# A change to a kernel

A Trainium2 kernel in raw Bass. Each change is traced through the code before it is run; then its result is given, and at the end why.

## The inputs

From the reference program:

~~~python
D_MODEL = 1024
BATCH = 1
SEQ = 512
DEPTH = 2
CHUNK = 64
N_MIXERS = 2
N_A = (DEPTH + 1) // 2
N_B = DEPTH // 2
N_HEADS_A = 16
HEAD_DIM_A = D_MODEL // N_HEADS_A
Q_BLOCK = 128
D_RNN = D_MODEL
N_BLOCKS_B = 8
BLOCK_B = D_RNN // N_BLOCKS_B
CONV_B = 4
LRU_C = 8.0
D_FF = 2816
CONV_F = 3
D_PLE = 256
LN_EPS = 1e-5
ALPHA = (2.0 * DEPTH) ** 0.25
BETA = (8.0 * DEPTH) ** -0.25
kernel_name = "fox_rglru_deepnorm_convffn_hybrid"
~~~

The reference program's inputs, by name, type and shape:

~~~text
x: float32 [1, 512, 1024]
p: float32 [2, 1, 512, 256]
a_w_in: float32 [1, 1024, 3088]
a_b_f: float32 [1, 16]
a_w_out: float32 [1, 1024, 1024]
b_w_in: float32 [1, 1024, 2048]
b_conv_w: float32 [1, 4, 1024]
b_conv_b: float32 [1, 1024]
b_w_a: float32 [1, 8, 128, 128]
b_b_a: float32 [1, 8, 128]
b_w_i: float32 [1, 8, 128, 128]
b_b_i: float32 [1, 8, 128]
b_lam: float32 [1, 1024]
b_w_out: float32 [1, 1024, 1024]
f_w_up: float32 [2, 1024, 5632]
f_conv_w: float32 [2, 3, 5632]
f_conv_b: float32 [2, 5632]
f_w_down: float32 [2, 2816, 1024]
ln1_g: float32 [2, 1024]
ln1_b: float32 [2, 1024]
ln2_g: float32 [2, 1024]
ln2_b: float32 [2, 1024]
ple_w: float32 [2, 256, 1024]
ple_gate_w: float32 [2, 1024, 1024]
ple_gate_b: float32 [2, 1024]
~~~

## The kernel

This version passes the check below. Parts that the changes do not touch are left out, as marked.

~~~python
from contextlib import ExitStack
import concourse.bass as bass
from concourse import mybir
F32 = mybir.dt.float32
F32R = mybir.dt.float32r
BF16 = mybir.dt.bfloat16
ALU = mybir.AluOpType
ACT = mybir.ActivationFunctionType
AX_X = mybir.AxisListType.X
P = 128
SEQ = 512
D_MODEL = 1024
DEPTH = 2
HEADS = 16
HEAD_DIM = D_MODEL // HEADS
D_FF = 2816
D_PLE = 256
CONV_F = 3
CONV_B = 4
LN_EPS = 1e-5
ALPHA = (2.0 * DEPTH) ** 0.25
KT = D_MODEL // P
FT = D_FF // P
PAIRS = HEADS // 2
PLE_TILES = D_PLE // P
QT = SEQ // P
UNIT = KT * P
ROW = SEQ * 4
DOWN_LAST = 3
SLOTS = 4
PIECES = 4
TURN_AT = 2
FIRST_AT = (1, 1, 4)
SECOND_AT = (0, 1, 3, 4, 5)
GATES_AT = (1, 4)
GATE_BANK = (4, 0, 5, 1)
NEXT_BANK = (2, 3, 6, 7)
MASKED = -3.0e38
LOG1P_TERMS = [1.0 / (2 * n + 1) for n in range(9)]
COLS = {}
def _columns():
    at = 0
    for layer in range(DEPTH):
        for name, n in (("ln1_g", KT), ("ln1_b", KT), ("ln2_g", KT), ("ln2_b", KT), ("gate_b", KT),
                        ("conv", 2 * FT * (CONV_F + 1))):
            COLS[name, layer] = at
            at += n
    for name, n in (("rg_conv", KT * (CONV_B + 1)), ("rg_ba", KT), ("rg_bi", KT), ("rg_lam", KT)):
        COLS[name] = at
        at += n
    return at
N_COLS = _columns()
class Phase:
    def __init__(self, slots, iters, first, filled, split_lead, used_lead):
        self.slots, self.iters, self.first, self.filled, self.split_lead, self.used_lead = (
            slots, iters, first, filled, split_lead, used_lead)
    def unit(self, i, r):
        return i * len(self.slots) + (self.first + r)
    def fills(self, i, r):
        stages = [s % SLOTS for s in self.slots]
        s = stages[r]
        return i * stages.count(s) + (self.filled[s] + stages[:r + 1].count(s))
    def stage_free(self, i, r):
        return i * len(self.slots) + (self.first + r + 1 + SLOTS - self.split_lead[r])
    def slot_free(self, i, r):
        return i * len(self.slots) + (self.first + r + 1 + SLOTS - self.used_lead[r])
    def done(self, i, r):
        return i * len(self.slots) + (self.first + r + 1 + SLOTS)
def plan():
    ring, apart = [3, 0, 1, 2], [7, 4, 5, 6]
    want = [("qkv", [0, 1, 2], PAIRS)]
    for layer in range(DEPTH):
        if layer:
            want += [("rgx", ring * 2, 1), ("rgg", ring * 2, 1)]
        want += [(f"out{layer}", ring + apart, 1), (f"up{layer}", ring, 2 * FT // 4),
                 (f"down{layer}", ring * (FT // 4) + ring[:FT % 4], 1), (f"ple{layer}", ring[FT % 4:], 1),
                 (f"gate{layer}", ring * 2, 1)]
    phases, first, filled = {}, 0, [0] * SLOTS
    last_split, last_used = [-SLOTS] * SLOTS, [-SLOTS] * SLOTS
    for name, slots, iters in want:
        last_used[SLOTS:] = [first - 1] * SLOTS
        split_lead, used_lead = [10 ** 6] * len(slots), [10 ** 6] * len(slots)
        before, at = list(filled), first
        for _ in range(iters):
            for r, s in enumerate(slots):
                split_lead[r] = min(split_lead[r], at - last_split[s % SLOTS])
                used_lead[r] = min(used_lead[r], at - last_used[s])
                last_split[s % SLOTS] = last_used[s] = at
                filled[s % SLOTS] += 1
                at += 1
        phases[name] = Phase(slots, iters, first, before, split_lead, used_lead)
        first = at
    return phases
def hybrid_trunk_kernel(nc, xT, pT, w_square, w_down, w_forget, b_forget, w_lru, columns, outT):
    phases = plan()
    with ExitStack() as ctx:
        def sem(name):
            return ctx.enter_context(nc.semaphore(name))
        start = (nc.sbuf_base + 63) // 64 * 64
        size = 207 * 1024
        ctx.enter_context(nc.sbuf_tensor("arena", [P, size // 4], F32))
        at = [start]
        def place(name, shape, dt, where=None):
            n = 4 if dt != BF16 else 2
            for k in shape[1:]:
                n *= k
            n = (n + 63) // 64 * 64
            where = at if where is None else where
            t = nc.alloc_sbuf_tensor_at(name, shape, dt, offset=where[0])
            where[0] += n
            assert where[0] <= start + size, name
            return t
        ident = place("ident", [P, P], F32)
        ident_bf = place("ident_bf", [P, P], BF16)
        mask_bf = place("mask_bf", [P, P], BF16)
        waiter = place("waiter", [P, 1], F32)
        norm_stat = place("norm_stat", [P, QT, 16], F32)
        at[0] = (at[0] + ROW - 1) // ROW * ROW
        x = place("x", [P, KT, SEQ], F32)
        x_hi_at = at[0]
        x_hi = place("x_hi", [P, KT, SEQ], F32R)
        mix_lo_at = at[0]
        x_lo = place("x_lo", [P, KT, SEQ], F32R)
        mix_hi = place("mix_hi", [P, KT, SEQ], F32R, [x_hi_at])
# ... lines 125 to 136 left out
        shared = at[0]
        assert x_hi_at % ROW == 0 and tmp_at % ROW == 0 and shared % ROW == 0
        small = [shared + 2 * FT * SEQ * 4]
        cols = place("cols", [P, N_COLS], F32, small)
# ... lines 141 to 154 left out
        k_b = place("k_b", [P, 2, SEQ], F32R, a)
        v_chan = place("v_chan", [P, SEQ], F32, a)
        v_tok = place("v_tok", [P, QT, P], F32, a)
        tri = QT * (QT + 1) // 2 * P
# ... lines 159 to 178 left out
        banks = [ctx.enter_context(nc.psum_tensor(f"bank{n}", [P, SEQ], F32)) for n in range(8)]
        rows_dram = nc.dram_tensor("norm_rows", (DEPTH, 32, P), F32, kind="Internal").ap()
        c_dram = nc.dram_tensor("forget_rows", (HEADS, 2, SEQ), F32, kind="Internal").ap()
# ... lines 182 to 192 left out
        fg_stored, row_loaded = sem("fg_stored"), sem("row_loaded")
        q_read, q_ready, kv_read, k_ready = sem("q_read"), sem("q_ready"), sem("kv_read"), sem("k_ready")
        vt_done, vt_read = sem("vt_done"), sem("vt_read")
        s_done, max_ready, exp_ready, probs_ready = (sem("s_done"), sem("max_ready"), sem("exp_ready"),
                                                     sem("probs_ready"))
        pt_done, pt_read, pv_done = sem("pt_done"), sem("pt_read"), sem("pv_done")
# ... lines 199 to 218 left out
        def low_of(n, t, half):
            return n * 2 * QT + 2 * t + half + 1
        def ln_bank(n, t, half):
            return banks[t + (half if n % 2 == 0 else 1 - half) * QT]
        def four(bank):
            return bank[:].rearrange("p (a n) -> p a n", a=4)
        def block_of(tile, t, half):
            return tile[:, 4 * half:4 * half + 4, t * P:(t + 1) * P]
        def rounds(engine, ph):
            if ph.iters == 1:
                yield 0
            else:
                with engine.Fori(0, ph.iters) as i:
                    yield i
        def one(t, m):
            return t[:, m, :] if isinstance(m, int) else t[:, bass.ds(m, 1), :].rearrange("p a n -> p (a n)")
        @block.sync
        def _(sp):
            for n in range(KT // 4):
                sp.dma_start(x[:, 2 * n:2 * n + 2, :], xT[:, 2 * n:2 * n + 2, :]).then_inc(x_loaded[n], 16)
            def norm_rows(n):
                if n == 0:
                    sp.wait_ge(flat_stored, 16)
                else:
                    sp.wait_ge(norm_ready, n * 2 * QT)
                src = rows_dram[n // 2, (n % 2) * 16:(n % 2) * 16 + 16, :].rearrange("a n -> (a n)")
                sp.dma_start(rows[:].rearrange("p a n -> p (a n)"),
                             src.partition_broadcast(P)).then_inc(rows_loaded, 16)
            square_first = 0
            for name, ph in phases.items():
                base, n, layer = square_first, len(ph.slots), int(name[-1]) if name[-1] in "01" else 0
                for i in rounds(sp, ph):
                    for r, place_at in enumerate(ph.slots):
# ... lines 252 to 254 left out
                        if name.startswith("down") or name.startswith("out"):
                            half, kp = r // (n // 2), r % (n // 2)
                            w, u = (w_down, layer * KT + half * 4) if name.startswith("down") else \
                                (w_square, base + half * 4)
                            src = w[u:u + 4, :, kp * 2 * P:(kp + 1) * 2 * P].rearrange("a p n -> p a n")
                            to = to.rearrange("p (a n) -> p a n", a=4)
                        elif name in ("rgx", "rgg"):
                            src = w_square[base + (r // 2) * 4 + r % 2 + (2 if name == "rgg" else 0)]
                        elif ph.iters == 1:
                            src = w_square[base + r]
                        else:
                            src = w_square[bass.ds(i * n + (base + r), 1), :, :].rearrange("a p n -> (a p) n")
                        sp.dma_start(to, src).then_inc(unit_loaded[s], 16)
# ... lines 268 to 275 left out
                if name == "rgg":
                    square_first += 2 * n
                elif name != "rgx" and not name.startswith("down"):
                    square_first += ph.iters * n
            for m in range(KT):
# ... lines 281 to 284 left out
        def _(pool):
# ... lines 286 to 296 left out
                                   pattern=[[-1, P]], channel_multiplier=1)
            pool.affine_select(out=up_to[:, 0:P], in_=up_to[:, 0:P], compare_op=ALU.is_ge, fill=0.0, base=0,
                               pattern=[[1, P]], channel_multiplier=-1)
            pool.affine_select(out=mask_bf[:], in_=mask_bf[:], compare_op=ALU.is_ge, fill=MASKED, base=0,
                               pattern=[[-1, P]], channel_multiplier=1)
            pool.drain()
            pool.sem_inc(consts_set, 1)
            for ph in phases.values():
                for i in rounds(pool, ph):
                    for r, place_at in enumerate(ph.slots):
                        s = place_at % SLOTS
                        high, low = (w_hi, w_lo) if place_at < SLOTS else (far_hi, far_lo)
                        pool.wait_ge(unit_loaded[s], ph.fills(i, r) * 16)
                        pool.wait_ge(unit_used, ph.slot_free(i, r))
                        if ph.iters > 1:
                            pool.tensor_tensor(waiter[:], waiter[:], waiter[:], ALU.mult)
                            pool.drain()
                        pool.tensor_scalar(high[:, s, :], stage[:, s, :], 1.0, 0.0, ALU.mult, ALU.add)
                        pool.drain()
                        for c in range(0, UNIT, UNIT // PIECES):
                            to = slice(c, c + UNIT // PIECES)
                            piece = pool.tensor_tensor(low[:, s, to], stage[:, s, to], high[:, s, to].bitcast(F32),
                                                       ALU.subtract)
                        piece.then_inc(unit_split, 1)
        @block.tensor
        def _(pe):
            pe.sem_inc(unit_used, SLOTS)
            def unit_ready(ph, i, r):
                pe.wait_ge(unit_split, ph.done(i, r))
            def three(out, s, c, m_hi, m_lo, first, last):
                pe.matmul(out, w_hi[:, s, c:c + P], m_hi, start=first, stop=False)
                pe.matmul(out, w_hi[:, s, c:c + P], m_lo, start=False, stop=False)
                return pe.matmul(out, w_lo[:, s, c:c + P], m_hi, start=False, stop=last)
            def whole_tile(ph, i, r, bank, hi, lo, beside={}):
                unit_ready(ph, i, r)
                for k in range(KT):
                    if k - 1 in beside:
                        beside[k - 1]()
                    mm = three(banks[bank][:], ph.slots[r] % SLOTS, k * P, hi[:, k, :], lo[:, k, :], k == 0, k == KT - 1)
                mm.then_inc(unit_used, 1)
            def token_three(out, w_at, c, m_hi, m_lo, first, last):
                high, low = (w_hi, w_lo) if w_at < SLOTS else (far_hi, far_lo)
                wide_hi = high[:, w_at % SLOTS, :].rearrange("p (a b n) -> p a b n", a=4, b=2)[:, :, c, :]
                wide_lo = low[:, w_at % SLOTS, :].rearrange("p (a b n) -> p a b n", a=4, b=2)[:, :, c, :]
                pe.matmul(four(out), m_hi, wide_hi, start=first, stop=False)
                pe.matmul(four(out), m_hi, wide_lo, start=False, stop=False)
                return pe.matmul(four(out), m_lo, wide_hi, start=False, stop=last)
            def turn_tile(n, t, half):
                pe.wait_ge(norm_ready, low_of(n, t, half))
                for a in range(4):
                    mm = pe.transpose(ln_bank(n, t, half)[:, a * P:(a + 1) * P],
                                      x[:, 4 * half + a, t * P:(t + 1) * P], ident[:])
                mm.then_inc(turn_done, 1)
            def turn_block(m, bank):
                for t in range(QT):
                    mm = pe.transpose(banks[bank][:, t * P:(t + 1) * P], x[:, m, t * P:(t + 1) * P], ident[:])
                mm.then_inc(block_turned, 1)
            pe.wait_ge(fg_w_loaded, 32)
            for k in range(KT):
                if k % 2 == 0:
                    pe.wait_ge(x_loaded[k // 2], 16)
                mm = pe.matmul(banks[5][0:HEADS, :], wf[:, k, :], x[:, k, :], start=(k == 0), stop=(k == KT - 1))
            mm.then_inc(fg_done, 1)
            def turn_forget():
                pe.wait_ge(consts_set, 1)
                pe.wait_ge(fg_chan, 1)
                for t in range(QT):
                    mm = pe.transpose(banks[6][:, t * HEADS:(t + 1) * HEADS], z_chan[:, t * P:(t + 1) * P],
                                      ident[0:HEADS, 0:HEADS])
                mm.then_inc(fg_turned, 1)
            def sum_forget():
                pe.wait_ge(fg_steps, 1)
                for t in range(QT):
                    mm = pe.matmul(banks[7][0:HEADS, t * P:SEQ], fg[:, 5, t * HEADS:(t + 1) * HEADS],
                                   up_to[:, 0:SEQ - t * P], start=(t == 0), stop=(t == QT - 1),
                                   skip_group_check=True)
                mm.then_inc(fg_summed, 1)
            qkv = phases["qkv"]
            S_AT = [(3, 384), (4, 0), (3, 0), (2, 0)]
            def project(j, r, bank, beside={}):
                whole_tile(qkv, j, r, bank, in_hi, in_lo, beside)
            def scores(j, h):
                pe.wait_ge(exp_ready, j * 8 + (h * 4 + 1))
                if h == 0:
                    pe.wait_ge(q_ready, j + 1)
                    pe.wait_ge(k_ready, j + 1)
                    pe.wait_ge(row_loaded, j * 16 + 16)
                for t in (3, 2, 0, 1):
                    bank, c = S_AT[t]
                    w = (t + 1) * P
                    pe.matmul(banks[bank][:, c:c + w], q_a[0:HEAD_DIM + 2, h, t * P:(t + 1) * P],
                              k_a[0:HEAD_DIM + 2, h, 0:w], start=True, stop=False, skip_group_check=True)
                    pe.matmul(banks[bank][:, c:c + w], q_b[:, h, t * P:(t + 1) * P], k_b[:, h, 0:w],
                              start=False, stop=False, skip_group_check=True)
                    mm = pe.matmul(banks[bank][:, c + w - P:c + w], ident_bf[:], mask_bf[:], start=False,
                                   stop=True, skip_group_check=True)
                mm.then_inc(s_done, 1)
            PT_AT = [(5, 0), (6, 0), (5, 0), (5, 256)]
            def turn_probs(j, h, step):
                if step == 0:
                    pe.wait_ge(probs_ready, j * 2 + (h + 1))
                pe.wait_ge(pt_read, j * 6 + (h * 3 + max(step, 1)))
                for kt in ((0,), (1,), (2, 3))[step]:
                    bank, c = PT_AT[kt]
                    for t in range(kt, QT):
                        a0 = (t * (t + 1) // 2 + kt) * P
                        mm = pe.transpose(banks[bank][:, c + (t - kt) * P:c + (t - kt + 1) * P],
                                          probs[:, h, a0:a0 + P], ident[:])
                mm.then_inc(pt_done, 1)
            def sum_values(j, tiles):
                if tiles[0] == 0:
                    pe.wait_ge(vt_read, j + 1)
                for kt in tiles:
                    w, c0 = (QT - kt) * P, sum(QT - t for t in range(kt)) * P
                    pe.wait_ge(pt_read, j * 6 + (3 + min(kt, 2) + 2))
                    for h in range(2):
                        mm = pe.matmul(banks[7][h * HEAD_DIM:(h + 1) * HEAD_DIM, kt * P:SEQ],
                                       v_tok[:, kt, h * HEAD_DIM:(h + 1) * HEAD_DIM], probs_t[:, h, c0:c0 + w],
                                       start=(kt == 0), stop=(kt == QT - 1), skip_group_check=True)
                if tiles[-1] == QT - 1:
                    mm.then_inc(pv_done, 1)
            def turn_values(j):
                pe.wait_ge(kv_read, j * 2 + 2)
                pe.wait_ge(o_read, j + 1)
                for t in range(QT):
                    mm = pe.transpose(banks[7][:, t * P:(t + 1) * P], v_chan[:, t * P:(t + 1) * P], ident[:])
                mm.then_inc(vt_done, 1)
            def head(j, h, at):
                steps = [lambda: turn_probs(j, h, 0), lambda: turn_probs(j, h, 1), lambda: turn_probs(j, h, 2)]
                if h == 1:
                    steps += [lambda: sum_values(j, (0, 1)), lambda: sum_values(j, (2, 3))]
                beside = {}
                for k, step in zip(at, steps):
                    beside.setdefault(k, []).append(step)
                return {k: (lambda todo=todo: [step() for step in todo]) for k, todo in beside.items()}
            def first_block(m):
                if m >= 3:
                    pe.wait_ge(x_tok_ready, m - 2)
                turn_block(m, 2 + m % 3)
            def turn_columns():
                pe.wait_ge(cols_loaded, 16)
                for layer in range(DEPTH):
                    c = COLS["ln1_g", layer]
                    mm = pe.transpose(banks[6][0:32, P + layer * P:2 * P + layer * P], cols[:, c:c + 32], ident[:])
                mm.then_inc(flat_done, 1)
            pe.wait_ge(x_lo_ready, KT)
            project(0, 0, 0, {1: turn_forget})
            project(0, 1, 1, {3: sum_forget, 4: lambda: first_block(0), 5: lambda: first_block(1),
                              6: lambda: first_block(2)})
            pe.wait_ge(q_read, 1)
            project(0, 2, 0, {1: turn_columns, 2: lambda: first_block(3), 3: lambda: first_block(4),
                              4: lambda: first_block(5), 5: lambda: first_block(6), 6: lambda: first_block(7)})
            pe.wait_ge(x_tok_ready, KT)
            pe.wait_ge(flat_read, 1)
            with pe.Fori(1, PAIRS) as j:
                scores(j - 1, 0)
                pe.wait_ge(kv_read, j * 2)
                project(j, 0, 0, {TURN_AT: lambda: turn_values(j - 1)})
                scores(j - 1, 1)
                project(j, 1, 1, head(j - 1, 0, FIRST_AT))
                pe.wait_ge(q_read, j + 1)
                project(j, 2, 0, head(j - 1, 1, SECOND_AT))
            def out_step(layer, half, t, k):
                ph = phases[f"out{layer}"]
                r = half * 4 + k // 2
                return token_three(ln_bank(2 * layer, t, half), ph.slots[r], k % 2, mix_hi[:, k, t * P:(t + 1) * P],
                                   mix_lo[:, k, t * P:(t + 1) * P], k == 0, k == KT - 1)
            def early_out(t, beside):
                for k in range(KT - 1):
                    if k % 2 == 0:
                        unit_ready(phases["out0"], 0, k // 2)
                    if t == 0:
                        pe.wait_ge(mix_lo_ready, k + 1)
                    out_step(0, 0, t, k)
                    if k in beside:
                        beside[k]()
            scores(PAIRS - 1, 0)
            pe.wait_ge(kv_read, PAIRS * 2)
            early_out(0, {TURN_AT: lambda: turn_values(PAIRS - 1)})
            scores(PAIRS - 1, 1)
            early_out(1, head(PAIRS - 1, 0, FIRST_AT))
            pe.wait_ge(exp_ready, PAIRS * 8 + 1)
            early_out(2, head(PAIRS - 1, 1, SECOND_AT))
            def finish_early_out():
                early_out_last = 3
                for k in range(KT - 1):
                    mm = out_step(0, 0, early_out_last, k)
                    if k % 2 == 1:
                        mm.then_inc(unit_used, 1)
                pe.wait_ge(mix_lo_ready, KT)
                for t in range(QT):
                    mm = out_step(0, 0, t, KT - 1)
                    mm.then_inc(sum_done if t < QT - 1 else unit_used, 1)
            def first_half_out():
                for k in range(KT):
                    if k % 2 == 0:
                        unit_ready(phases["out1"], 0, k // 2)
                    pe.wait_ge(mix_lo_ready, KT + max(k + 1, QT if k == 0 else 0))
                    for t in range(QT):
                        mm = out_step(1, 0, t, k)
                        if k == KT - 1 and t < QT - 1:
                            mm.then_inc(sum_done, 1)
                    if k % 2 == 1:
                        mm.then_inc(unit_used, 1)
            def second_half_out(layer, n):
                beside = {(2, 0): (0, 0), (2, 1): (0, 1), (3, 1): (1, 0), (3, 2): (1, 1)}
                for t in range(QT):
                    for k in range(KT):
                        if (t, k) in beside:
                            turn_tile(n, *beside[t, k])
                        if t == 0 and k % 2 == 0:
                            unit_ready(phases[f"out{layer}"], 0, 4 + k // 2)
                        mm = out_step(layer, 1, t, k)
                        if t == QT - 1 and k % 2 == 1:
                            mm.then_inc(unit_used, 1)
                    if t < QT - 1:
                        mm.then_inc(sum_done, 1)
                turn_tile(n, 2, 0)
                turn_tile(n, 2, 1)
                turn_tile(n, 3, 0)
            def square_phase(name, n, at_banks, last_turn, bank_free):
                ph = phases[name]
                def high_step(k, r):
                    c, s = k * P, ph.slots[r] % SLOTS
                    if k == 0:
                        unit_ready(ph, 0, r)
                        bank_free(r)
                    pe.matmul(at_banks[r][:], w_hi[:, s, c:c + P], x_hi[:, k, :], start=(k == 0), stop=False)
                    pe.matmul(at_banks[r][:], w_lo[:, s, c:c + P], x_hi[:, k, :], start=False, stop=False)
                def low_step(k, r):
                    c, s = k * P, ph.slots[r] % SLOTS
                    mm = pe.matmul(at_banks[r][:], w_hi[:, s, c:c + P], x_lo[:, k, :], start=False,
                                   stop=(k == KT - 1))
                    if k == KT - 1:
                        mm.then_inc(unit_used, 1)
                pe.wait_ge(ln_hi, low_of(n, QT - 1, 0))
                for k in range(4):
                    for r in range(3):
                        high_step(k, r)
                    if k == 1 and last_turn is not None:
                        last_turn()
                pe.wait_ge(ln_lo, low_of(n, QT - 1, 0))
                for k in range(4):
                    for r in range(3):
                        low_step(k, r)
                pe.wait_ge(ln_hi, low_of(n, QT - 1, 1))
                pe.wait_ge(ln_lo, low_of(n, QT - 1, 1))
                for r in range(3):
                    for k in range(4, KT):
                        high_step(k, r)
                        low_step(k, r)
                for k in range(KT):
                    high_step(k, 3)
                    low_step(k, 3)
            def up_phase(layer):
                name, n = f"up{layer}", 2 * layer
                ph = phases[name]
                square_phase(name, n, banks[0:4], lambda: turn_tile(n, 3, 1),
                             lambda r: pe.wait_ge(ln_lo, low_of(n, r, 0)))
                with pe.Fori(1, ph.iters) as i:
                    for r in range(4):
                        pe.wait_ge(tile_read[name], i * 4 + (r - 3))
                        whole_tile(ph, i, r, r, x_hi, x_lo)
            def down_step(layer, half, t, k):
                ph = phases[f"down{layer}"]
                r = half * (FT // 2) + k // 2
                return token_three(ln_bank(2 * layer + 1, t, half), ph.slots[r], k % 2, h_hi[:, k, t * P:(t + 1) * P],
                                   h_lo[:, k, t * P:(t + 1) * P], k == 0, k == FT - 1)
            def down_phase(layer, n):
                ph = phases[f"down{layer}"]
                together = FT - 2 * DOWN_LAST
                for half in range(2):
                    for k in range(FT if half == 0 else together):
                        if k % 2 == 0:
                            unit_ready(ph, 0, half * (FT // 2) + k // 2)
                        if half == 0:
                            pe.wait_ge(h_lo_ready, layer * FT + 2 + k + 1)
                        for t in range(QT):
                            mm = down_step(layer, half, t, k)
                            if k == FT - 1 and t < QT - 1:
                                mm.then_inc(sum_done, 1)
                        if k % 2 == 1:
                            mm.then_inc(unit_used, 1)
                beside = {(2, 2): (0, 0), (2, 4): (0, 1)}
                for t in range(QT):
                    for k in range(together, FT):
                        if (t, k - together) in beside:
                            turn_tile(n, *beside[t, k - together])
                        if t == 0 and k % 2 == 0:
                            unit_ready(ph, 0, FT // 2 + k // 2)
                        mm = down_step(layer, 1, t, k)
                        if t == QT - 1 and k % 2 == 1:
                            mm.then_inc(unit_used, 1)
                    if t < QT - 1:
                        mm.then_inc(sum_done, 1)
            def ple_tile(layer, m):
# ... lines 593 to 596 left out
                if m < 4:
                    t, half = m // 2, m % 2
                    pe.wait_ge(x_back, low_of(layer, t, half))
                else:
                    pe.wait_ge(tile_read[f"ple{layer}"], m - 3)
                pe.wait_ge(p_lo_ready, (layer + 1) * 2)
                for k in range(PLE_TILES):
                    mm = three(banks[GATE_BANK[m % 4]][:], ph.slots[r] % SLOTS, (c * 2 + k) * P, p_hi[:, k, :],
                               p_lo[:, k, :], k == 0, k == 1)
                mm.then_inc(emb_done if c < 3 else unit_used, 1)
            def embed_and_turn(layer, n):
                ple_tile(layer, 0)
# ... lines 609 to 619 left out
            def gate_phase(layer, n):
                name = f"gate{layer}"
                square_phase(name, n, [banks[b] for b in GATE_BANK], None,
                             lambda r: pe.wait_ge(tile_read[f"ple{layer}"], 5 + r))
                for r in range(4, 8):
                    pe.wait_ge(tile_read[name], r - 3)
                    beside = {}
                    if layer == 0 and r >= 6:
                        beside = {k: (lambda m=m: next_block(m)) for k, m in zip((1, 3), (2 * r - 12, 2 * r - 11))}
                    whole_tile(phases[name], 0, r, GATE_BANK[r % 4], x_hi, x_lo, beside)
            def next_block(m):
                pe.wait_ge(tile_read["gate0"], m + 1)
                if m == 0:
                    pe.wait_ge(x_back, low_of(0, QT - 1, 1))
                if m >= 4:
                    pe.wait_ge(x_tok_ready, KT + m - 3)
                turn_block(m, NEXT_BANK[m % 4])
            def rest_of_layer(layer):
                if layer == 0:
                    finish_early_out()
                else:
                    first_half_out()
                second_half_out(layer, 2 * layer)
                up_phase(layer)
                down_phase(layer, 2 * layer + 1)
                embed_and_turn(layer, 2 * layer + 1)
                gate_phase(layer, 2 * layer + 1)
            rest_of_layer(0)
            def rg_gate_products(m):
                pe.wait_ge(rg_conv, m + 1)
                if m >= 2:
                    pe.wait_ge(rg_sig, m - 1)
                    pe.wait_ge(rg_input, m - 1)
                bank = 2 + 2 * (m % 2)
                pe.matmul(banks[bank][:], w_ai[:, m, 0:P], conv_x[:, m % 4, :], start=True, stop=True)
                pe.matmul(banks[bank + 1][:], w_ai[:, m, P:2 * P], conv_x[:, m % 4, :], start=True,
                          stop=True).then_inc(rg_gates, 1)
            def rg_tile(name, m, bank, beside={}):
                whole_tile(phases[name], 0, m, bank, in_hi, in_lo, beside)
# ... lines 659 to 674 left out
            for m in range(2, KT):
                if m < 6:
                    pe.wait_ge(rg_sig, KT - 1 if m < 4 else KT)
                    pe.wait_ge(rg_input, KT - 1 if m < 4 else KT)
                else:
                    pe.wait_ge(rg_state, m + 1)
                rg_tile("rgg", m, m)
            rest_of_layer(1)
        @block.vector
        def _(dve):
# ... lines 685 to 700 left out
            def summed(n, layer, half, t):
                ph = phases[f"out{layer}" if n % 2 == 0 else f"down{layer}"]
                if t < QT - 1:
                    dve.wait_ge(sum_done, (n * 2 + half) * (QT - 1) + t + 1)
                else:
                    dve.wait_ge(unit_used, ph.done(0, (half + 1) * len(ph.slots) // 2 - 1))
                bank = ln_bank(n, t, half)
                dve.scalar_tensor_tensor(four(bank), block_of(x, t, half), ALPHA, four(bank), ALU.mult, ALU.add)
                dve.drain()
                dve.bn_stats(norm_stat[:, t, half * 6:half * 6 + 6], bank[:])
                dve.drain()
            def centred(n, t, half):
                bank = ln_bank(n, t, half)
                gain = rows[:, 0, half * SEQ:(half + 1) * SEQ]
                dve.scalar_tensor_tensor(bank[:], bank[:], norm_stat[:, t, 12:13], gain, ALU.subtract, ALU.mult)
                dve.drain()
            def normed(n, t, half):
                bias = rows[:, 1, half * SEQ:(half + 1) * SEQ].rearrange("p (a n) -> p a n", a=4)
                dve.scalar_tensor_tensor(block_of(x, t, half), four(ln_bank(n, t, half)), norm_stat[:, t, 15:16],
                                         bias, ALU.mult, ALU.add).then_inc(norm_ready, 1)
            def norm_low(n, t, half):
                dve.wait_ge(ln_hi, low_of(n, t, half))
                dve.tensor_tensor(block_of(x_lo, t, half), four(ln_bank(n, t, half)),
                                  block_of(x_hi, t, half).bitcast(F32), ALU.subtract).then_inc(ln_lo, 1)
# ... lines 725 to 771 left out
            def queries(j, scored):
# ... lines 773 to 783 left out
                dve.drain()
                dve.sem_inc(q_read, 1)
                dve.tensor_copy(q_b[HEAD_DIM:P, :, :], q_a[0:HEAD_DIM, :, :])
                dve.drain()
                dve.sem_inc(q_ready, 1)
            def keys_low(j):
                dve.wait_ge(kv_read, j * 2 + 1)
                for h in range(2):
                    dve.tensor_tensor(k_b[HEAD_DIM:P, h, :], banks[1][h * HEAD_DIM:(h + 1) * HEAD_DIM, :],
                                      k_a[0:HEAD_DIM, h, :].bitcast(F32), ALU.subtract)
                dve.drain()
                dve.sem_inc(k_ready, 1)
            def maxima(j, h):
                dve.wait_ge(s_done, j * 2 + (h + 1))
                for t, (bank, c) in ((3, (2, 0)), (2, (3, 0)), (0, (3, 384)), (1, (4, 0))):
                    mx = dve.tensor_reduce(stat[:, h, t:t + 1], banks[bank][:, c:c + (t + 1) * P], AX_X, ALU.max,
                                           negate=True)
                    mx.then_inc(max_ready, 1)
            def normalise(j, h):
                dve.wait_ge(exp_ready, j * 8 + (h * 4 + 5))
                dve.reciprocal(stat[:, h, 8:12], stat[:, h, 4:8])
                dve.drain()
                for t in range(QT):
                    a0, w = t * (t + 1) // 2 * P, (t + 1) * P
                    nm = dve.tensor_scalar(probs[:, h, a0:a0 + w], probs[:, h, a0:a0 + w],
                                           stat[:, h, 8 + t:9 + t], None, ALU.mult)
                dve.drain()
                dve.sem_inc(probs_ready, 1)
            def mixed(j):
                dve.wait_ge(mix_hi_ready, j + 1)
                lo = mix_lo[:, bass.ds(j, 1), :].rearrange("p a n -> p (a n)")
                hi = mix_hi[:, bass.ds(j, 1), :].rearrange("p a n -> p (a n)")
                dve.tensor_tensor(lo, banks[7][:], hi.bitcast(F32), ALU.subtract)
                dve.drain()
                dve.sem_inc(mix_lo_ready, 1)
                dve.sem_inc(o_read, 1)
# ... lines 820 to 874 left out
            def embed(layer):
                for k in range(PLE_TILES):
                    dve.wait_ge(p_hi_ready, layer * 2 + k + 1)
                    dve.tensor_tensor(p_lo[:, k, :], p_in[:, k, :], p_hi[:, k, :].bitcast(F32),
                                      ALU.subtract).then_inc(p_lo_ready, 1)
            def gate(layer):
                name = f"gate{layer}"
                last = layer == DEPTH - 1
                with dve.Fori(0, 2) as i:
                    for r in range(4):
# ... lines 885 to 890 left out
                        dve.drain()
                        dve.tensor_tensor(xm if last else gate_bank, gate_bank, xm, ALU.add).then_inc(emb_added, 1)
                        if not last:
                            dve.wait_ge(x_hi_ready, i * 4 + (KT + r + 1))
# ... lines 895 to 899 left out
            def rest_of_layer(layer):
                layer_norm(2 * layer, layer)
                conv_ffn(layer)
                embed(layer)
                layer_norm(2 * layer + 1, layer)
                gate(layer)
            dve.sem_inc(h_lo_ready, 2)
            rest_of_layer(0)
            def rg_convolve(m):
                c = m * (CONV_B + 1) + COLS["rg_conv"]
                dve.wait_ge(rg_first, m + 1)
                for lag in range(1, CONV_B):
                    dve.scalar_tensor_tensor(conv_x[:, m % 4, lag:SEQ], banks[m % 2][:, 0:SEQ - lag],
                                             cols[:, c + CONV_B - 1 - lag:c + CONV_B - lag],
                                             conv_x[:, m % 4, lag:SEQ], ALU.mult, ALU.add)
                    dve.drain()
                dve.sem_inc(rg_conv, 1)
            def rg_gated_input(m):
                dve.wait_ge(rg_sig, m + 1)
                dve.tensor_tensor(drive[:, m % 2, :], banks[3 + 2 * (m % 2)][:], conv_x[:, m % 4, :],
                                  ALU.mult).then_inc(rg_input, 1)
            def rg_scan(m):
                dve.wait_ge(rg_sqrt, m + 1)
                half_t = banks[6 + m % 2][:]
                dve.scalar_tensor_tensor(half_t, decay[:, m % 2, :], 1.0, half_t, ALU.add, ALU.mult)
                dve.drain()
                dve.tensor_tensor(half_t, half_t, drive[:, m % 2, :], ALU.mult)
                dve.drain()
                dve.tensor_tensor_scan(state[:, m, :], decay[:, m % 2, :], half_t, 0.0, ALU.mult,
                                       ALU.add).then_inc(rg_state, 1)
            def rg_output(m):
                dve.wait_ge(rg_gelu, m + 1)
                dve.wait_ge(rg_state, m + 1)
                dve.tensor_tensor(banks[m][:], state[:, m, :], banks[m][:], ALU.mult).then_inc(rg_y, 1)
            def rg_low(m):
                dve.wait_ge(mix_hi_ready, m + 1 + KT)
                dve.tensor_tensor(mix_lo[:, m, :], banks[m][:], mix_hi[:, m, :].bitcast(F32),
                                  ALU.subtract).then_inc(mix_lo_ready, 1)
            for m in range(4):
                rg_convolve(m)
            rg_gated_input(0)
            rg_gated_input(1)
            rg_convolve(4)
            rg_scan(0)
            rg_scan(1)
            rg_convolve(5)
            rg_gated_input(2)
            rg_gated_input(3)
            rg_convolve(6)
            rg_scan(2)
            rg_scan(3)
            rg_gated_input(4)
            rg_gated_input(5)
            rg_convolve(7)
            rg_scan(4)
            rg_scan(5)
            rg_gated_input(6)
            rg_gated_input(7)
            rg_scan(6)
            rg_scan(7)
            for m in range(KT + 1):
                if m < KT:
                    rg_output(m)
                if m > 0:
                    rg_low(m - 1)
            rest_of_layer(1)
        @block.scalar
        def _(act):
            def deviation(n, t):
                act.wait_ge(var_ready, n * QT + t + 1)
                act.activation(norm_stat[:, t, 14:15], norm_stat[:, t, 13:14], ACT.Sqrt,
                               bias=LN_EPS).then_inc(dev_ready, 1)
            def norm_high(n, t, half):
                act.wait_ge(turn_done, low_of(n, t, half))
                act.copy(block_of(x_hi, t, half), four(ln_bank(n, t, half))).then_inc(ln_hi, 1)
            def channel_rows(n, layer, t, half):
                act.wait_ge(ln_lo, low_of(n, t, half))
                act.copy(block_of(x, t, half), four(ln_bank(n, t, half))).then_inc(x_back, 1)
            def token_block(m, bank):
                act.wait_ge(block_turned, m + 1)
                act.copy(x[:, m % KT, :], banks[bank][:]).then_inc(x_tok_ready, 1)
            act.dma_start(wf[:], w_forget).then_inc(fg_w_loaded, 16)
            act.dma_start(bf[:], b_forget).then_inc(fg_w_loaded, 16)
            for n in range(KT // 4, KT // 2):
                act.dma_start(x[:, 2 * n:2 * n + 2, :], xT[:, 2 * n:2 * n + 2, :]).then_inc(x_loaded[n], 16)
            act.dma_start(cols[:], columns).then_inc(cols_loaded, 16)
            for m in range(KT):
                if m % 2 == 0:
                    act.wait_ge(x_loaded[m // 2], 16)
                act.copy(in_hi[:, m, :], x[:, m, :]).then_inc(x_hi_ready, 1)
            act.wait_ge(fg_abs, 1)
            act.activation(fg[:, 1, :], fg[:, 1, :], ACT.Exp, scale=-1.0).then_inc(fg_exp, 1)
            for m in range(3):
                token_block(m, 2 + m % 3)
            act.wait_ge(fg_rows, 1)
            act.dma_start(c_dram, c_rows[:].bitcast(F32)).then_inc(fg_stored, 16)
            act.wait_ge(lam_abs, 1)
            act.activation(lam4[:, 1, :], lam4[:, 1, :], ACT.Exp, scale=-1.0).then_inc(lam_exp, 1)
            act.wait_ge(fg_stored, 16)
            act.wait_ge(cols_loaded, 16)
            def keys(j, scored):
                act.wait_ge(unit_used, phases["qkv"].done(j, 1))
                if scored:
                    act.wait_ge(s_done, j * 2)
                act.dma_start(k_a[HEAD_DIM:HEAD_DIM + 2, :, :].bitcast(F32),
                              c_dram.rearrange("(j h) s n -> j s h n", h=2)[bass.ds(j, 1), :, :, :]
                              .rearrange("a s h n -> (a s) h n")).then_inc(row_loaded, 16)
                for to in (k_a, k_b):
                    for h in range(2):
                        act.copy(to[0:HEAD_DIM, h, :], banks[1][h * HEAD_DIM:(h + 1) * HEAD_DIM, :])
                act.drain()
                act.sem_inc(kv_read, 1)
            def values(j, turned):
                act.wait_ge(unit_used, phases["qkv"].done(j, 2))
                if turned:
                    act.wait_ge(vt_done, j)
                act.copy(v_chan[:], banks[0][:]).then_inc(kv_read, 1)
            def token_values(j):
                act.wait_ge(vt_done, j + 1)
                act.copy(v_tok[:].rearrange("p t c -> p (t c)"), banks[7][:]).then_inc(vt_read, 1)
            def exponentials(j, h, weighed):
                if weighed:
                    act.wait_ge(pt_done, j * 6 - (3 - h * 3))
                for n, (t, (bank, c)) in enumerate(((3, (2, 0)), (2, (3, 0)), (0, (3, 384)), (1, (4, 0)))):
                    act.wait_ge(max_ready, j * 8 + (h * 4 + max(n + 1, 3 if n in (1, 2) else 0)))
                    a0, w = t * (t + 1) // 2 * P, (t + 1) * P
                    act.activation(probs[:, h, a0:a0 + w], banks[bank][:, c:c + w], ACT.Exp,
                                   bias=stat[:, h, t:t + 1], accum_out=stat[:, h, 4 + t:5 + t])
                    act.drain()
                    act.sem_inc(exp_ready, 1)
            def turned_probs(j, h, weighed):
                for step, (bank, a0, w) in enumerate(((5, 0, 512), (6, 512, 384), (5, 896, 384))):
                    act.wait_ge(pt_done, j * 6 + (h * 3 + step + 1))
                    if step == 0 and weighed:
                        act.wait_ge(pv_done, j)
                    act.copy(probs_t[:, h, a0:a0 + w], banks[bank][:, 0:w]).then_inc(pt_read, 1)
            def outputs(j):
                act.wait_ge(pv_done, j + 1)
                act.copy(mix_hi[:, bass.ds(j, 1), :].rearrange("p a n -> p (a n)"), banks[7][:])\
                    .then_inc(mix_hi_ready, 1)
            def attend(j, j_next, project_it, first):
                exponentials(j, 0, not first)
                token_values(j)
                exponentials(j, 1, not first)
                turned_probs(j, 0, not first)
                if project_it:
                    keys(j_next, True)
                turned_probs(j, 1, not first)
                outputs(j)
                if project_it:
                    values(j_next, True)
            act.sem_inc(pt_read, 1)
            act.sem_inc(exp_ready, 1)
            keys(0, False)
            act.wait_ge(flat_done, 1)
            act.copy(flat[:].rearrange("p a n -> p (a n)"), banks[6][0:32, P:P + DEPTH * P]).then_inc(flat_read, 1)
            for m in range(3, KT):
                token_block(m, 2 + m % 3)
            act.wait_ge(flat_read, 1)
            act.dma_start(rows_dram.rearrange("l r n -> r l n"), flat[:]).then_inc(flat_stored, 16)
            values(0, False)
            attend(0, 1, True, True)
            with act.Fori(2, PAIRS) as j:
                attend(j - 1, j, True, False)
            attend(PAIRS - 1, None, False, False)
            def conv_ffn(layer):
                name = f"up{layer}"
                base = COLS["conv", layer]
                with act.Fori(0, FT // 2) as i:
                    for half in range(2):
                        act.wait_ge(unit_used, phases[name].done(i, half * 2 + 1))
                        act.wait_ge(h_lo_ready, i * 2 + (layer * FT + half + 1))
                        for part in (1, 0):
                            r = half * 2 + part
                            c = (i * 4 + r) * (CONV_F + 1) + base
                            act.activation(tmp[:, r, :], banks[r][:], ACT.Identity, bias=cols[:, bass.ds(c + 3, 1)],
                                           scale=cols[:, bass.ds(c + 2, 1)]).then_inc(conv_first, 1)
                        act.wait_ge(conv_done, i * 4 + (layer * 2 * FT + half * 2 + 1))
                        act.activation(tmp[:, half * 2 + 1, :], tmp[:, half * 2 + 1, :],
                                       ACT.Gelu_apprx_tanh).then_inc(gelu_done, 1)
                        act.wait_ge(h_ready, i * 2 + (layer * FT + half + 1))
                        act.copy(h_hi[:, bass.ds(i * 2 + half, 1), :].rearrange("p a n -> p (a n)"),
                                 tmp[:, half * 2, :]).then_inc(h_hi_ready, 1)
            def embedding_input(layer):
                act.wait_ge(unit_used, phases[f"up{layer}"].done(2 * FT // 4 - 1, 3))
                act.wait_ge(h_lo_ready, layer * FT + 2 + FT)
                act.dma_start(p_in[:], pT[layer]).then_inc(p_loaded, 16)
                act.wait_ge(p_loaded, 16 * (layer + 1))
                for k in range(PLE_TILES):
                    act.copy(p_hi[:, k, :], p_in[:, k, :]).then_inc(p_hi_ready, 1)
            def embedding(layer, m):
                if m % 4 < 3:
                    act.wait_ge(emb_done, layer * 6 + m // 4 * 3 + m % 4 + 1)
                else:
                    act.wait_ge(unit_used, phases[f"ple{layer}"].done(0, m // 4))
                act.copy(emb[:, m, :], banks[GATE_BANK[m % 4]][:]).then_inc(tile_read[f"ple{layer}"], 1)
            def gate(layer):
                name = f"gate{layer}"
                for m in range(KT):
                    gate_bank = banks[GATE_BANK[m % 4]][:]
                    c = COLS["gate_b", layer] + m
                    act.wait_ge(unit_used, phases[name].done(0, m))
                    act.activation(gate_bank, gate_bank, ACT.Sigmoid, bias=cols[:, c:c + 1]).then_inc(gated, 1)
                    if layer < DEPTH - 1:
                        act.wait_ge(emb_added, m + 1)
                        act.copy(in_hi[:, m, :], gate_bank).then_inc(x_hi_ready, 1)
                        act.wait_ge(x_lo_ready, KT + m + 1)
                        act.copy(x[:, m, :], gate_bank).then_inc(tile_read[name], 1)
                        if m in (5, 6):
                            for block_at in (2 * m - 10, 2 * m - 9):
                                token_block(KT + block_at, NEXT_BANK[block_at % 4])
            def layer_norm_in(n, layer):
                for t in range(QT):
                    deviation(n, t)
                    norm_high(n, t, 0)
                    norm_high(n, t, 1)
# ... lines 1116 to 1141 left out
            def rest_of_layer(layer):
                layer_norm_in(2 * layer, layer)
                conv_ffn(layer)
                embedding_input(layer)
                layer_norm_out(2 * layer + 1, layer)
                gate(layer)
            rest_of_layer(0)
            act.wait_ge(lam_abs, 2)
            def rg_conv_first(m):
                c = m * (CONV_B + 1) + COLS["rg_conv"]
                act.wait_ge(unit_used, phases["rgx"].done(0, m))
                if m >= 4:
                    act.wait_ge(rg_input, m - 3)
                act.activation(conv_x[:, m % 4, :], banks[m % 2][:], ACT.Identity,
                               bias=cols[:, c + CONV_B:c + CONV_B + 1],
                               scale=cols[:, c + CONV_B - 1:c + CONV_B]).then_inc(rg_first, 1)
            def rg_sigmoids(m):
                c = COLS["rg_ba"] + m
                d = COLS["rg_bi"] + m
                act.wait_ge(rg_gates, m + 1)
                act.activation(gate_r[:, m % 2, :], banks[2 + 2 * (m % 2)][:], ACT.Sigmoid, bias=cols[:, c:c + 1])
                act.activation(banks[3 + 2 * (m % 2)][:], banks[3 + 2 * (m % 2)][:], ACT.Sigmoid,
                               bias=cols[:, d:d + 1])
                act.drain()
                act.sem_inc(rg_sig, 1)
            def rg_decays(m):
                if m >= 2:
                    act.wait_ge(rg_state, m)
                for n in (m, m + 1):
                    act.activation(banks[6 + n % 2][:], gate_r[:, n % 2, :], ACT.Tanh, scale=lam4[:, 5, n:n + 1])
                for n in (m, m + 1):
                    act.activation(decay[:, n % 2, :], gate_r[:, n % 2, :], ACT.Exp, scale=lam4[:, 0, n:n + 1])
                act.drain()
                for n in (m, m + 1):
                    act.activation(banks[6 + n % 2][:], banks[6 + n % 2][:], ACT.Sqrt).then_inc(rg_sqrt, 1)
            def rg_gelu_of(m):
                act.wait_ge(unit_used, phases["rgg"].done(0, m))
                act.activation(banks[m][:], banks[m][:], ACT.Gelu_apprx_tanh).then_inc(rg_gelu, 1)
            def rg_high(m):
                act.wait_ge(rg_y, m + 1)
                act.copy(mix_hi[:, m, :], banks[m][:]).then_inc(mix_hi_ready, 1)
            rg_conv_first(0)
            for m in range(4, KT):
# ... lines 1185 to 1201 left out
def _tiles(w):
    k, n = w.shape[0] // P, w.shape[1] // P
    return w.reshape(k, P, n, P).transpose(2, 1, 0, 3).reshape(n, P, k * P)
def _per_channel(v):
    return v.reshape(-1, P).T
def kernel(**inputs):
# ... lines 1208 to 1214 left out
    def rest(layer):
        up = _tiles(g["f_w_up"][layer])
        out = [up[half * FT + j] for j in range(FT) for half in range(2)]
        ple = _tiles(g["ple_w"][layer])
        out += [np.concatenate([ple[4 * n + c] for c in range(4)], axis=1) for n in range(2)]
        return out + list(_tiles(g["ple_gate_w"][layer]))
# ... lines 1221 to 1247 left out
    ins = [nc.dram_tensor(n, a.shape, F32, kind="ExternalInput").ap() for n, a in arrays.items()]
    out = nc.dram_tensor("outT", (KT, P, SEQ), F32, kind="ExternalOutput").ap()
# ... lines 1250 to 1253 left out
~~~

## The check

Each version is built for the chip and then run in the instruction-level simulator with its race detector on. The run must end, and the outputs must be finite and agree with the reference within bounds. A version can fail by a data race, a semaphore race, a deadlock, NaN or inf, wrong values, a read of memory that it has not written, or a refusal by the build. The simulator fills memory that was never written with NaN and refuses most reads of bytes that still belong to an earlier tile.

## Change 1, to the kernel above

~~~diff
--- before.py
+++ after.py
@@ -30,8 +30,9 @@
 SLOTS = 4
 PIECES = 4
 TURN_AT = 2
-FIRST_AT = (1, 1, 4)
-SECOND_AT = (0, 1, 3, 4, 5)
+FIRST_AT = (1, 1, 5)
+VALUE_BANK = 4
+SECOND_AT = (0, 1, 5, 6, 6)
 GATES_AT = (1, 4)
 GATE_BANK = (4, 0, 5, 1)
 NEXT_BANK = (2, 3, 6, 7)
@@ -384,6 +385,8 @@
                 for t in (3, 2, 0, 1):
                     bank, c = S_AT[t]
                     w = (t + 1) * P
+                    if h == 0 and bank == VALUE_BANK:
+                        pe.wait_ge(kv_read, j * 2 + 2)
                     pe.matmul(banks[bank][:, c:c + w], q_a[0:HEAD_DIM + 2, h, t * P:(t + 1) * P],
                               k_a[0:HEAD_DIM + 2, h, 0:w], start=True, stop=False, skip_group_check=True)
                     pe.matmul(banks[bank][:, c:c + w], q_b[:, h, t * P:(t + 1) * P], k_b[:, h, 0:w],
@@ -454,8 +457,8 @@
                 project(j, 0, 0, {TURN_AT: lambda: turn_values(j - 1)})
                 scores(j - 1, 1)
                 project(j, 1, 1, head(j - 1, 0, FIRST_AT))
-                pe.wait_ge(q_read, j + 1)
-                project(j, 2, 0, head(j - 1, 1, SECOND_AT))
+                pe.wait_ge(exp_ready, j * 8 + 1)
+                project(j, 2, VALUE_BANK, head(j - 1, 1, SECOND_AT))
             def out_step(layer, half, t, k):
                 ph = phases[f"out{layer}"]
                 r = half * 4 + k // 2
@@ -1013,7 +1016,7 @@
                 act.wait_ge(unit_used, phases["qkv"].done(j, 2))
                 if turned:
                     act.wait_ge(vt_done, j)
-                act.copy(v_chan[:], banks[0][:]).then_inc(kv_read, 1)
+                act.copy(v_chan[:], banks[VALUE_BANK if turned else 0][:]).then_inc(kv_read, 1)
             def token_values(j):
                 act.wait_ge(vt_done, j + 1)
                 act.copy(v_tok[:].rearrange("p t c -> p (t c)"), banks[7][:]).then_inc(vt_read, 1)
~~~

### Trace

1. The diff by hunk.
   - Constants: `FIRST_AT` becomes (1, 1, 5), `SECOND_AT` becomes (0, 1, 5, 6, 6), and `VALUE_BANK = 4` is new.
   - `scores`: for h == 0, before the bank 4 tile (t = 1), PE waits `kv_read` >= j*2+2.
   - PE loop: the wait `q_read` >= j+1 goes, `exp_ready` >= j*8+1 comes, and the value projection writes bank 4 instead of bank 0.
   - `values`: the ACT copy reads bank 4 when `turned`, else bank 0.

2. Producer and consumer of the value tile. Pair 0: `project(0, 2, 0, ...)` writes bank 0 and `values(0, False)` reads bank 0. Pairs 1 to 7: `project(j, 2, VALUE_BANK, ...)` writes bank 4. They are read by `attend(j-1, j, True, ...)`, whose `values(j_next, True)` reads bank 4. Pair 1 comes from `attend(0, 1, True, True)`, also `turned`. Banks agree for every pair. The copy waits `unit_used` at `done(j, 2)`, incremented by the last matmul of that projection. An fp32 PSUM read by ACT is legal.

3. Does the value projection overwrite scores still being read? `scores(j-1, 1)` puts t = 1 in bank 4, columns 0..255. Readers are `maxima(j-1, 1)` on DVE and `exponentials(j-1, 1)` on ACT. `exp_ready` starts at 1 and gains 4 per head. After pair j-1, head 1, it is 1 + 8j, exactly the new wait: 9 for j = 1, 33 for j = 4, 57 for j = 7. The last exponential is t = 1 and is followed by `act.drain()`, then the increment. It waited `max_ready` at (j-1)*8+8, so the DVE read of bank 4 is finished too. Bank 4 is free.

4. Do the scores of the next pair overwrite the value tile before ACT has copied it? `scores(j, 0)` writes t = 3 in bank 2, t = 2 and t = 0 in bank 3, then t = 1 in bank 4. Before that the new wait needs `kv_read` >= 2j+2. Each pair gives one increment from `keys` and one from `values`, in ACT order, so 2j+2 is reached only at completion of `values(j)`. For pair 0 the value is 2, for pair 4 it is 10, for pair 7 it is 16. In the loop the argument is j-1, giving 2j. `scores(j, 1)` comes later on PE and needs no wait of its own for this. The same wait separates ACT and PE on the bank, so no collision under the Trainium skill's PSUM page.

5. What did the removed `q_read` wait protect? DVE reads bank 0 in `queries(j)`, and the old value projection wrote bank 0. Now the next writer of bank 0 is `project(j+1, 0, 0)`, or `early_out(0)` after the last pair. Both follow `scores(j, 0)`, which waits `q_ready` >= j+1. In `queries` the printed tail drains, increments `q_read`, copies, drains, then increments `q_ready`. So `q_ready` implies the guarantee of `q_read`. Part of `queries` is left out, but the old `q_read` increment stood for its bank reads. The first trip's `pe.wait_ge(q_read, 1)` remains for bank 0 of pair 0.

6. Bank 1: `project(j+1, 1, 1)` follows `scores(j, 0)`, which waits `k_ready` >= j+1, and `kv_read` is waited too. This is unaffected by the hunk.

7. Could the new `exp_ready` wait deadlock? At that point PE has issued `scores(j-1, 1)` and `head(j-1, 0)`. ACT's `exponentials(j-1, 1, ...)` waits `pt_done` >= (j-1)*6, transposes of the former pair, and `max_ready`. Before it stands `token_values(j-1)`, needing `turn_values(j-1)` in `project(j, 0)`, already issued. The DVE side needs `s_done` = 2j, already given. The former `turn_probs(j-1, 1, 0)` inside this projection already depended on these exponentials through `normalise`, after only its first k step, so the new wait moves that dependence slightly forward. No DVE work can need those intervening three matmuls, since they signal nothing. No cycle.

8. Could the new `kv_read` wait deadlock? For `values(j)` ACT must pass `turned_probs(j-1, 0)`, `keys(j)`, `turned_probs(j-1, 1)` and `outputs(j-1)`. They need `pt_done` up to 6j, `s_done` = 2j, `unit_used` of r = 1, and `pv_done` = j. All come from PE instructions before `scores(j, 0)`. For pair 0 ACT needs `flat_done` and block turns, all issued before the loop. Closed.

9. The moved steps. `whole_tile` runs `beside[k-1]` for k = 1..7, so keys 0..6 are reached; key 6 runs before k = 7. `early_out` has k in 0..6 and runs key 6 after its own step. `setdefault` keeps two steps at key 6, in order `sum_values` (0, 1), then (2, 3). The last one increments `pv_done`. None is dropped.

10. The bank reuse in moved steps. `turn_probs` step 2 reuses bank 5 under `pt_read` >= j*6+h*3+2; with the initial 1 that means the step 0 copy is finished. Step 1 in bank 6 waits for all of the prior head. `sum_values` waits at j*6+5, +6, +7, matching the copies of head 1. Bank 7 is guarded by `vt_read` and, for the next turn, `o_read`; the initial `o_read` increment lies in left-out lines, but this guard is untouched. Value accumulation in bank 4 is interleaved only with banks 5, 6 and 7, so no `start` clears its bits.

11. Entry and exit. Bank 4 was used by `first_block` for m = 2 and 5; `x_tok_ready` >= KT precedes the loop. After it, `early_out` uses banks 0 to 2 and its last tile bank 3; bank 4 is next touched in `second_half_out(0)`, after `exp_ready` = 65 and `kv_read` = 16.

12. `v_chan` is rewritten by `values(j)` only after `vt_done` >= j, meaning `turn_values(j-1)` has read it. `turn_values(j)` waits `kv_read` 2j+2, so it sees the new data.

13. Weighing. No fault was found. The riskiest new access is the `scores(j, 0)` write to bank 4 against ACT's value copy; `pe.wait_ge(kv_read, j * 2 + 2)` closes it. The opposite direction is closed by `pe.wait_ge(exp_ready, j * 8 + 1)`, and the removed wait is covered by `q_ready`. The forecast is that the version passes.

Verdict before the run: it passes the check (chance of passing: 94 in 100).

### Result

The version passed the check. It also gave the right result on a Trainium2 chip.

## Why change 1 passed

A near version failed with a data race:

~~~text
PsumBankConflict: PSUM bank conflict (core 0): Activation READ(bank0) and the earlier DVE READ(bank0) both use PSUM bank 0, partitions 0-31, and nothing orders them: the earlier instruction is DVE instruction #74 and engine Activation is only synchronized with DVE instructions through #71.
Prior Instruction I-5280 : DVE TensorScalarPtr out=[dt.float32r@q_b_78_set:[[1024, 64], [1, 512]]] in=[dt.float32@bank0_set:[[512, 64], [1, 512]], 0.125, dt.float32@q_a_76_set:[[1024, 64], [1, 512]]] op0=AluOpType.mult reverse0=False op1=AluOpType.subtract reverse1=False apply_transpose=False is_tensor_scalar_addr=False is_scalar_tensor_tensor=True is_tensor_tensor_scan=False negate_second_output=False 
[cut]
~~~

From that version to this one:

~~~diff
--- before.py
+++ after.py
@@ -1017,5 +1017,5 @@
                 if turned:
                     act.wait_ge(vt_done, j)
-                act.copy(v_chan[:], banks[0][:]).then_inc(kv_read, 1)
+                act.copy(v_chan[:], banks[VALUE_BANK if turned else 0][:]).then_inc(kv_read, 1)
             def token_values(j):
                 act.wait_ge(vt_done, j + 1)
~~~

The value projection now writes bank 4, while the queries stay in bank 0, where DVE reads them. `banks[VALUE_BANK if turned else 0]` makes ACT read the bank that PE filled: bank 0 for pair 0, bank 4 for pairs 1 to 7.

The near version kept `banks[0]`. The change also removed `pe.wait_ge(q_read, j + 1)`. That wait used to put DVE's query reads before the value projection, and through `unit_used` before ACT's copy. Without it, ACT's read of bank 0 met the DVE instruction that writes `q_b` from bank 0. The message gives ACT as synchronized through #71, against DVE #74. The ACT instruction is cut off, so its identity as the `v_chan` copy is likely. That copy would also have taken queries for values (not run).

The Trainium skill's PSUM page decides it: two engines on one bank and quadrant collide, even when both only read.

Bank 4 is held both ways. `exp_ready` >= j*8+1 puts the last readers of the former scores before the projection. `kv_read` >= j*2+2 puts ACT's copy before the next scores in bank 4. Bank 0 is next written by PE after `scores` has waited for `q_ready`, which DVE increments after `q_read`.

The trace in hindsight. The forecast was right. Step 2 decided it by matching the banks pair by pair; steps 3 to 5 closed the reuse of banks 4 and 0.

Step 11 is false: after the loop, "bank 4 is next touched in `second_half_out(0)`". `scores(PAIRS - 1, 0)` and `scores(PAIRS - 1, 1)` write it first. Step 4 had covered the first of them with `kv_read` 16, so the result stands.

Step 5 asked only which PE write the removed wait protected. It also ordered ACT's copy after DVE's reads of bank 0, which the near run exposes. Step 5 leaned on the partly left-out `queries`, and step 10 on a left-out `o_read` increment. The simulator pass settles both doubts for the checker.

To carry over. When a matmul output moves to another PSUM bank and a wait is removed with it, check that every reader moved too, and whether the removed wait also ordered two reading engines on the old bank.
